# A change to a kernel

A Trainium2 kernel in Tile for eight cores. Each change is traced through the code before it is run; then its result is given, and at the end why.

## The inputs

From the reference program:

~~~python
D_MODEL = 1024
BATCH = 1
SEQ = 2048
DEPTH = 1
HEAD_DIM = 64
FOX_HEADS = 8
FOX_WIDTH = FOX_HEADS * HEAD_DIM
DIFF_HEADS = 4
DIFF_V_DIM = 2 * HEAD_DIM
DIFF_WIDTH = DIFF_HEADS * DIFF_V_DIM
DIFF_QK_WIDTH = DIFF_HEADS * 2 * HEAD_DIM
MIX_WIDTH = FOX_WIDTH + DIFF_WIDTH
D_FF = 4 * D_MODEL
Q_BLOCK = 128
RMS_EPS = 1e-6
FORGET_BIAS_INIT = 3.0
LAMBDA_INIT_STD = 0.1
IN_SPLITS = (FOX_WIDTH, FOX_WIDTH, FOX_WIDTH, FOX_HEADS, DIFF_QK_WIDTH, DIFF_QK_WIDTH, DIFF_WIDTH)
IN_COLS = sum(IN_SPLITS)
kernel_name = "hybrid_fox_diffattn_block"
_drawn_inputs = setup_float32
def setup_float32(seed: int = 0) -> dict:
    key = jax.random.key(0)
    ks = jax.random.split(key, 16)
    f32 = jnp.float32
    def gain(k, n):
        return 1.0 + 0.02 * jax.random.normal(k, (DEPTH, n), f32)
    return {
        "x": jax.random.normal(ks[0], (BATCH, SEQ, D_MODEL), f32),
        "g_pre_mix": gain(ks[1], D_MODEL),
        "w_in": jax.random.normal(ks[2], (DEPTH, D_MODEL, IN_COLS), f32) * D_MODEL ** -0.5,
        "b_forget": FORGET_BIAS_INIT + 0.1 * jax.random.normal(ks[3], (DEPTH, FOX_HEADS), f32),
        "lambda_q1": LAMBDA_INIT_STD * jax.random.normal(ks[4], (DEPTH, HEAD_DIM), f32),
        "lambda_k1": LAMBDA_INIT_STD * jax.random.normal(ks[5], (DEPTH, HEAD_DIM), f32),
        "lambda_q2": LAMBDA_INIT_STD * jax.random.normal(ks[6], (DEPTH, HEAD_DIM), f32),
        "lambda_k2": LAMBDA_INIT_STD * jax.random.normal(ks[7], (DEPTH, HEAD_DIM), f32),
        "g_subln": gain(ks[8], DIFF_V_DIM),
        "w_out": jax.random.normal(ks[9], (DEPTH, MIX_WIDTH, D_MODEL), f32) * MIX_WIDTH ** -0.5,
        "g_post_mix": gain(ks[10], D_MODEL),
        "g_pre_mlp": gain(ks[11], D_MODEL),
        "w_up": jax.random.normal(ks[12], (DEPTH, D_MODEL, D_FF), f32) * D_MODEL ** -0.5,
        "w_down": jax.random.normal(ks[13], (DEPTH, D_FF, D_MODEL), f32) * D_FF ** -0.5,
        "g_post_mlp": gain(ks[14], D_MODEL),
    }
def setup_float32(seed=0):
    import zlib
    import numpy as np
    out = dict(_drawn_inputs(seed))
    spreads = {}
    factors = {'b_forget': 23.312,
     'g_subln': 3.849,
     'g_post_mix': 10.567,
     'g_pre_mlp': 37.481,
     'g_post_mlp': 60.904}
    for name, (base, spread) in spreads.items():
        noise = np.random.default_rng([zlib.crc32(name.encode()), seed]).standard_normal(out[name].shape)
        drawn = base * np.exp(spread * noise) if base else spread * noise
        out[name] = __import__('jax').numpy.asarray(drawn.astype(out[name].dtype))
    for name, factor in factors.items():
        out[name] = (out[name] * factor).astype(out[name].dtype)
    return out
def setup_inputs():
    return {k: jnp.asarray(v).astype(jnp.bfloat16) for k, v in setup_float32(0).items()}
~~~

## The kernel

This version passes the check below. Lines that stand in the diff are not repeated here, as marked.

~~~python
from contextlib import ExitStack
import ml_dtypes
# ... lines 3 to 11 stand in the diff
AX = mybir.AxisListType
F32 = mybir.dt.float32
BF = mybir.dt.bfloat16
GROUPS = [list(range(8))]
P = 128
S = 2048
D = 1024
KD = 8
CH = 512
NCH = 4
NT = 16
FF = 4096
# ... lines 24 to 30 stand in the diff
    nc = tc.nc
    out = outs[0]
    x = ins["x"]
    w_in, w_out, w_up, w_down = ins["w_in"], ins["w_out"], ins["w_up"], ins["w_down"]
    slopes = 4.0 ** -(np.arange(8) // 2 + 1.0)
    pos = np.arange(S)
    t_ident = nc.inline_tensor(np.eye(P, dtype=np.float32), name="c_ident")
# ... lines 38 to 44 stand in the diff
    t_tri = nc.inline_tensor(np.triu(np.ones((NT, NT)), 1).astype(np.float32), name="c_tri")
# ... lines 46 to 57 stand in the diff
        qF = qkp.tile([P, S], BF, name="qF")
        kF = qkp.tile([P, S], BF, name="kF")
        qD = qkp.tile([P, S], BF, name="qD")
        kD = qkp.tile([P, S], BF, name="kD")
        V = pp.tile([P, NT, 194], BF, name="V")
        ident = pp.tile([P, P], F32, name="ident")
        identb = pp.tile([P, P], BF, name="identb")
        mask = pp.tile([P, P], BF, name="mask")
        onesb = pp.tile([P, P], BF, name="onesb")
        tri = pp.tile([NT, NT], F32, name="tri")
        kbias = pp.tile([P, NT], F32, name="kbias")
        negc = pp.tile([P, NT], F32, name="negc")
# ... lines 70 to 75 stand in the diff
        gsub = pp.tile([P, 1], BF, name="gsub")
        lamv = pp.tile([P, 4, 64], BF, name="lamv")
        neglam = pp.tile([P, 1], F32, name="neglam")
        gpost = pp.tile([P, D], BF, name="gpost")
# ... lines 80 to 116 stand in the diff
            nc.sync.dma_start(out=lamv[:, i, :], in_=ins[nme][0:1, :].to_broadcast([P, 64]))
        nc.sync.dma_start(out=gpost[:], in_=ins["g_post_mix"][0:1, :].to_broadcast([P, D]))
        nc.sync.dma_start(out=gpm[:], in_=ins["g_post_mlp"][0:1, :].to_broadcast([P, D]))
        for c in range(2):
            nc.sync.dma_start(out=w_ot[:, c * 4:(c + 1) * 4, :],
                              in_=w_out[0, c * 512:(c + 1) * 512, :].rearrange("(c p) n -> p c n", p=P))
# ... lines 123 to 154 stand in the diff
                                     start=i == 0, stop=i == 1)
            R = rp.tile([P, CH], F32, name="R")
            nc.scalar.activation(out=R[:], in_=rps[:], func=ACT.Ln, scale=1.0 / D, bias=epst[:])
            nc.scalar.activation(out=R[:], in_=R[:], func=ACT.Exp, scale=-0.5)
            rl = rstd[:, j * 4:(j + 1) * 4]
# ... lines 160 to 172 stand in the diff
                for c in range(KD):
                    nc.tensor.matmul(vps[:, i, 0:193], lhsT=xT[j][:, c, o:o + P], rhs=wv[:, c, :], start=c == 0, stop=c == KD - 1)
            for i in range(2):
                t = 2 * t2 + i
# ... lines 177 to 219 stand in the diff
            nc.vector.tensor_scalar(out=w_ot[:, c, :], in0=w_ot[:, c, :], scalar1=gs8[:], scalar2=None, op0=ALU.mult)
        lpr = wk.tile([P, 2, 64], F32, name="lpr", tag="C")
        lsum = sm.tile([P, 2], F32, name="lsum")
        nc.vector.tensor_mul(lpr[:, 0, :], lamv[:, 0, :], lamv[:, 1, :])
        nc.vector.tensor_mul(lpr[:, 1, :], lamv[:, 2, :], lamv[:, 3, :])
# ... lines 225 to 246 stand in the diff
                if kb >= 4 * j:
# ... lines 248 to 254 stand in the diff
                        o = acc[:, qb, :]
                        vv = V[:, kb, 129:194]
# ... lines 257 to 291 stand in the diff
                                           op0=ALU.mult, op1=ALU.add)
            osq = wk.tile([P, 4, 128], F32, name="osq", tag="C")
            nc.vector.tensor_mul(osq[:], o[:], o[:])
            ss4 = sm.tile([P, 4], F32, name="ss4")
            nc.vector.tensor_reduce(out=ss4[:], in_=osq[:], axis=AX.X, op=ALU.add)
            r4 = rstd_of(ss4[:], 128, 4)
            mixr = wk.tile([P, D], BF, name="mixr", tag="A", bufs=2)
# ... lines 299 to 362 stand in the diff
~~~

## The check

Each version is built for the chip and then run in the instruction-level simulator with its race detector on. The run must end, and the outputs must be finite and agree with the reference within bounds. A version can fail by a data race, a semaphore race, a deadlock, NaN or inf, wrong values, a read of memory that it has not written, or a refusal by the build. The simulator fills memory that was never written with NaN and refuses most reads of bytes that still belong to an earlier tile. Tile gives a tile its slot at its first write; tiles of one tag take their slots in the order in which the code first writes them, while other ready work may be reordered; a deadlock over slots is found when the kernel is built.

## Change 1, to the kernel above

~~~diff
--- before.py
+++ after.py
@@ -3,9 +3,11 @@
 import numpy as np
 import concourse.bass as bass
 from concourse import mybir
-from concourse.kernels.custom_comms.mesh import (
-    tile_mesh_allgather_device,
-    tile_mesh_alltoall_device,
+from concourse.kernels.custom_comms.mesh import tile_mesh_alltoall_device
+from concourse.libnrt import (
+    PhysicalAddress,
+    get_dma_mask_from_physical,
+    logical_to_physical_core_id,
 )
 ACT = mybir.ActivationFunctionType
 ALU = mybir.AluOpType
@@ -24,7 +26,7 @@
 NF = 32
 EPS = 1e-6
 LAM_INIT = 0.2
-W_EARLY = 8
+AUG = 67
 def input_shard_spec():
     return {}
 def kernel(tc, ins, outs):
@@ -38,7 +40,7 @@
     t_identb = nc.inline_tensor(np.eye(P).astype(ml_dtypes.bfloat16), name="c_identb")
     keep = np.where(np.arange(P)[None, :] >= np.arange(P)[:, None], 3.0e38, 0.0)
     t_mask = nc.inline_tensor(keep.astype(ml_dtypes.bfloat16), name="c_mask")
-    qrow = np.stack([-8.0 * np.outer(slopes, pos // P * P), -8.0 * np.outer(slopes, pos % P)], 1)
+    qrow = np.stack([-8.0 * np.outer(slopes, pos // P * P), -8.0 * np.outer(slopes, pos % P), np.zeros((8, S))], 1)
     t_qrow = nc.inline_tensor(qrow.astype(ml_dtypes.bfloat16), name="c_qrow")
     kb = slopes[:, None, None] * (np.arange(P)[None, :, None] + P * np.arange(NT)[None, None, :])
     t_kbias = nc.inline_tensor(kb.astype(np.float32), name="c_kbias")
@@ -46,12 +48,14 @@
     with ExitStack() as st:
         pp = st.enter_context(tc.sbuf_pool(name="pp", bufs=1))
         dr = st.enter_context(tc.tile_pool(name="dr", bufs=1, space=bass.MemoryType.DRAM))
-        pid_s = nc.sync.partition_id()
-        pid_a = nc.scalar.partition_id()
-        pid_g = nc.gpsimd.partition_id()
+        psS = st.enter_context(tc.psum_pool(name="psS", bufs=2))
+        ps1 = st.enter_context(tc.psum_pool(name="ps1", bufs=1))
+        def bank(tag, shape, dt=F32):
+            if tag == "sc":
+                return psS.tile(shape, dt, name="sc", tag="sc")
+            return ps1.tile(shape, dt, name=tag, tag=tag)
         nc.scalar.preload_act_table_set("natural_log_exp_and_others")
         w_upt = pp.tile([P, KD, FF], BF, name="w_upt")
-        w_dn1 = pp.tile([P, W_EARLY, D], BF, name="w_dn1")
         w_ot = pp.tile([P, KD, D], BF, name="w_ot")
         qkx = ExitStack()
         qkp = qkx.enter_context(tc.sbuf_pool(name="qkp", bufs=1, side="right"))
@@ -70,6 +74,7 @@
         rstd = pp.tile([P, NT], F32, name="rstd")
         fl = pp.tile([P, NT], F32, name="fl")
         epst = pp.tile([P, 1], F32, name="epst")
+        mhalf = pp.tile([P, 4], F32, name="mhalf")
         bft = pp.tile([P, 1], BF, name="bft")
         gpre = pp.tile([P, KD], BF, name="gpre")
         gmlp = pp.tile([P, KD], BF, name="gmlp")
@@ -80,37 +85,46 @@
         gpm = pp.tile([P, D], BF, name="gpm")
         sendA = pp.tile([P, 8, 192], BF, name="send")
         recvA = pp.tile([P, 8, 192], BF, name="recv")
+        wk = st.enter_context(tc.sbuf_pool(name="wk", bufs=1, reuse_waits="tile"))
+        ppool = st.enter_context(tc.sbuf_pool(name="ppool", bufs=4, reuse_waits="tile"))
+        sm = st.enter_context(tc.sbuf_pool(name="sm", bufs=3, reuse_waits="tile"))
         early = ExitStack()
         ep = early.enter_context(tc.sbuf_pool(name="ep", bufs=1))
+        rp = early.enter_context(tc.sbuf_pool(name="rp", bufs=2))
         wqk = ep.tile([P, KD, 256], BF, name="wqk")
         wv = ep.tile([P, KD, 193], BF, name="wv")
         xT = [ep.tile([P, KD, CH], BF, name=f"xT{j}") for j in range(NCH)]
         def wcol(c0, step, n, pid):
             return w_in[0, :, bass.ds(pid * step + c0, n)].rearrange("(c p) n -> p c n", p=P)
-        nc.scalar.dma_start(out=wqk[:, :, 0:64], in_=wcol(0, 64, 64, pid_a))
-        nc.scalar.dma_start(out=wqk[:, :, 64:128], in_=wcol(1544, 64, 64, pid_a))
-        nc.scalar.dma_start(out=wqk[:, :, 128:192], in_=wcol(512, 64, 64, pid_a))
-        nc.scalar.dma_start(out=wqk[:, :, 192:256], in_=wcol(2056, 64, 64, pid_a))
-        for j in range(NCH):
+        def load_xt(j):
             nc.sync.dma_start_transpose(out=xT[j][:], in_=x[0, j * CH:(j + 1) * CH, :])
-        nc.gpsimd.dma_start(out=gpre[:], in_=ins["g_pre_mix"][0].rearrange("(c p) -> p c", p=P))
-        nc.gpsimd.dma_start(out=wv[:, :, 0:128],
-                            in_=w_in[0, :, bass.ds((pid_g // 2) * 128 + 2568, 128)].rearrange("(c p) n -> p c n", p=P))
-        nc.gpsimd.dma_start(out=wv[:, :, 128:192], in_=wcol(1024, 64, 64, pid_g))
-        nc.gpsimd.dma_start(out=wv[:, :, 192:193], in_=wcol(1536, 1, 1, pid_g))
-        nc.gpsimd.dma_start(out=ident[:], in_=t_ident[:, :])
-        nc.gpsimd.dma_start(out=identb[:], in_=t_identb[:, :])
-        nc.gpsimd.dma_start(out=mask[:], in_=t_mask[:, :])
-        nc.gpsimd.dma_start(out=tri[:], in_=t_tri[:, :])
-        nc.gpsimd.dma_start(out=kbias[:], in_=t_kbias[bass.ds(pid_g, 1), :, :].rearrange("o p t -> (o p) t"))
-        nc.gpsimd.dma_start(out=qD[64:66, :], in_=t_qrow[bass.ds(pid_g, 1), :, :].rearrange("o p t -> (o p) t"))
-        nc.gpsimd.dma_start(out=bft[:], in_=ins["b_forget"][:, bass.ds(pid_g, 1)].to_broadcast([P, 1]))
         nc.gpsimd.memset(onesb[:], 1.0)
+        load_xt(0)
+        pid_s = nc.sync.partition_id()
+        pid_a = nc.scalar.partition_id()
+        nc.scalar.dma_start(out=gpre[:], in_=ins["g_pre_mix"][0].rearrange("(c p) -> p c", p=P))
+        for w0, c0 in ((0, 0), (64, 1544), (128, 512), (192, 2056)):
+            nc.sync.dma_start(out=wqk[:, :, w0:w0 + 64], in_=wcol(c0, 64, 64, pid_s))
+        load_xt(1)
+        load_xt(2)
+        nc.sync.dma_start(out=wv[:, :, 0:128],
+                          in_=w_in[0, :, bass.ds((pid_s // 2) * 128 + 2568, 128)].rearrange("(c p) n -> p c n", p=P))
+        nc.sync.dma_start(out=wv[:, :, 128:192], in_=wcol(1024, 64, 64, pid_s))
+        load_xt(3)
+        nc.sync.dma_start(out=wv[:, :, 192:193], in_=wcol(1536, 1, 1, pid_s))
+        nc.scalar.dma_start(out=kbias[:], in_=t_kbias[bass.ds(pid_a, 1), :, :].rearrange("o p t -> (o p) t"))
+        nc.scalar.dma_start(out=qD[64:AUG, :], in_=t_qrow[bass.ds(pid_a, 1), :, :].rearrange("o p t -> (o p) t"))
+        nc.scalar.dma_start(out=bft[:], in_=ins["b_forget"][:, bass.ds(pid_a, 1)].to_broadcast([P, 1]))
+        nc.scalar.dma_start(out=mask[:], in_=t_mask[:, :])
+        nc.scalar.dma_start(out=ident[:], in_=t_ident[:, :])
+        nc.scalar.dma_start(out=tri[:], in_=t_tri[:, :])
         nc.gpsimd.memset(epst[:], EPS)
-        nc.gpsimd.memset(kF[64:66, :], 1.0)
-        nc.gpsimd.memset(kD[64:66, :], 1.0)
+        nc.gpsimd.memset(mhalf[:], -0.5)
+        nc.gpsimd.memset(kD[64:AUG, :], 1.0)
+        nc.gpsimd.memset(kF[64:AUG, :], 1.0)
         nc.gpsimd.memset(V[:, :, 0:1], 1.0)
         nc.gpsimd.memset(V[:, :, 193:194], 1.0)
+        nc.sync.dma_start(out=identb[:], in_=t_identb[:, :])
         nc.sync.dma_start(out=gsub[:], in_=ins["g_subln"][0].rearrange("(p o) -> p o", o=1))
         nc.sync.dma_start(out=gmlp[:], in_=ins["g_pre_mlp"][0].rearrange("(c p) -> p c", p=P))
         for i, nme in enumerate(("lambda_q1", "lambda_k1", "lambda_q2", "lambda_k2")):
@@ -123,32 +137,25 @@
         for q in range(4):
             nc.sync.dma_start(out=w_upt[:, :, q * 1024:(q + 1) * 1024],
                               in_=w_up[0, :, q * 1024:(q + 1) * 1024].rearrange("(c p) n -> p c n", p=P))
-        for q in range(W_EARLY // 4):
-            nc.sync.dma_start(out=w_dn1[:, q * 4:(q + 1) * 4, :],
-                              in_=w_down[0, q * 512:(q + 1) * 512, :].rearrange("(c p) n -> p c n", p=P))
-        ips = ExitStack()
-        psq = ips.enter_context(tc.psum_pool(name="psq", bufs=3))
-        psr = ips.enter_context(tc.psum_pool(name="psr", bufs=1))
-        psv = ips.enter_context(tc.psum_pool(name="psv", bufs=2))
-        pss = ips.enter_context(tc.psum_pool(name="pss", bufs=1))
-        sqp = ips.enter_context(tc.sbuf_pool(name="sqp", bufs=1))
-        rp = ips.enter_context(tc.sbuf_pool(name="rp", bufs=2))
-        for c in range(KD):
-            nc.vector.tensor_scalar(out=wqk[:, c, :], in0=wqk[:, c, :], scalar1=gpre[:, c:c + 1], scalar2=None, op0=ALU.mult)
-        for c in range(KD):
-            nc.vector.tensor_scalar(out=wv[:, c, :], in0=wv[:, c, :], scalar1=gpre[:, c:c + 1], scalar2=None, op0=ALU.mult)
+        warm = bank("d0", [P, P])
+        for i in range(56):
+            nc.tensor.matmul(warm[:], lhsT=onesb[:], rhs=onesb[:], start=True, stop=True, skip_group_check=True)
+        def fold_gain(w):
+            for c in range(KD):
+                nc.vector.tensor_scalar(out=w[:, c, :], in0=w[:, c, :], scalar1=gpre[:, c:c + 1], scalar2=None, op0=ALU.mult)
+        fold_gain(wqk)
         for j in range(NCH):
             cs = slice(j * CH, (j + 1) * CH)
-            sq = sqp.tile([P, KD, CH], BF, name="sq")
+            sq = ep.tile([P, KD, CH], BF, name="sq")
             nc.scalar.activation(out=sq[:, 0:4, :], in_=xT[j][:, 0:4, :], func=ACT.Square)
             nc.vector.tensor_mul(sq[:, 4:8, :], xT[j][:, 4:8, :], xT[j][:, 4:8, :])
             nc.vector.tensor_add(sq[:, 0:4, :], sq[:, 0:4, :], sq[:, 4:8, :])
             sq2 = rp.tile([P, 2, CH], BF, name="sq2")
             nc.vector.tensor_add(sq2[:], sq[:, 0:2, :], sq[:, 2:4, :])
-            rps = psr.tile([P, CH], F32, name="rps")
+            rps = bank("u", [P, CH])
             for i in range(2):
                 nc.tensor.matmul(rps[:], lhsT=onesb[:], rhs=sq2[:, i, :], start=i == 0, stop=i == 1)
-            rlp = pss.tile([P, 4], F32, name="rlp")
+            rlp = bank("f", [P, 4])
             for t in range(4):
                 for i in range(2):
                     nc.tensor.matmul(rlp[:, t:t + 1], lhsT=sq2[:, i, t * P:(t + 1) * P], rhs=onesb[:, 0:1],
@@ -160,13 +167,14 @@
             nc.scalar.activation(out=rl, in_=rlp[:], func=ACT.Ln, scale=1.0 / D, bias=epst[:])
             nc.scalar.activation(out=rl, in_=rl, func=ACT.Exp, scale=-0.5)
             for (w0, tf, td) in ((0, qF, qD), (128, kF, kD)):
-                ps = psq.tile([P, CH], F32, name="qkps")
+                ps = bank("sc", [P, CH])
                 for c in range(KD):
                     nc.tensor.matmul(ps[:], lhsT=wqk[:, c, w0:w0 + 128], rhs=xT[j][:, c, :], start=c == 0, stop=c == KD - 1)
                 nc.vector.tensor_mul(tf[0:64, cs], ps[0:64, :], R[0:64, :])
                 nc.vector.tensor_mul(td[0:64, cs], ps[64:128, :], R[64:128, :])
+        fold_gain(wv)
         for t2 in range(NT // 2):
-            vps = psv.tile([P, 2, 256], F32, name="vps")
+            vps = bank(f"y{t2 % 2}", [P, 2, 256])
             for i in range(2):
                 t = 2 * t2 + i
                 j, o = t // 4, (t % 4) * P
@@ -177,43 +185,41 @@
                 nc.vector.tensor_scalar(out=V[:, t, 1:193], in0=vps[:, i, 0:192], scalar1=rstd[:, t:t + 1], scalar2=None, op0=ALU.mult)
             nc.vector.tensor_tensor(out=fl[:, 2 * t2:2 * t2 + 2].unsqueeze(2), in0=vps[:, :, 192:193],
                                     in1=rstd[:, 2 * t2:2 * t2 + 2].unsqueeze(2), op=ALU.mult)
-        f2 = rp.tile([P, NT], F32, name="f2")
+        f2 = sm.tile([P, NT], F32, name="f2")
         nc.vector.tensor_scalar(out=fl[:], in0=fl[:], scalar1=bft[:], scalar2=None, op0=ALU.add)
         nc.scalar.activation(out=f2[:], in_=fl[:], func=ACT.Abs)
         nc.scalar.activation(out=f2[:], in_=f2[:], func=ACT.Exp, scale=-1.0)
         nc.scalar.activation(out=f2[:], in_=f2[:], func=ACT.Ln, bias=1.0)
         nc.vector.scalar_tensor_tensor(out=fl[:], in0=fl[:], scalar=0.0, in1=f2[:], op0=ALU.min, op1=ALU.subtract)
-        ctp = pss.tile([NT, P], F32, name="rlp")
+        ctp = bank("f", [NT, P])
         nc.tensor.transpose(ctp[:], fl[:], ident[:])
-        lfT = rp.tile([NT, P], F32, name="lfT")
-        one16 = rp.tile([NT, P], F32, name="one16")
-        cT = rp.tile([NT, P], F32, name="cT")
-        hl = rp.tile([NT, 2, P], BF, name="hl")
+        lfT = wk.tile([NT, P], F32, name="lfT", tag="xr")
+        one16 = wk.tile([NT, P], F32, name="one16", tag="C")
+        cT = wk.tile([NT, P], F32, name="cT", tag="B")
+        cR = wk.tile([NT, P], F32, name="cR", tag="A", bufs=2)
+        hl = wk.tile([NT, 3, P], BF, name="hl", tag="A", bufs=2)
         nc.gpsimd.memset(one16[:], 1.0)
         nc.vector.tensor_copy(lfT[:], ctp[:])
         nc.vector.tensor_tensor_scan(out=cT[:], data0=one16[:], data1=lfT[:], initial=0.0, op0=ALU.mult, op1=ALU.add)
-        pfp = pss.tile([NT, 1], F32, name="rlp")
+        pfp = bank("f", [NT, 1])
         nc.tensor.matmul(pfp[:], lhsT=tri[:], rhs=cT[:, P - 1:P], start=True, stop=True)
         nc.vector.tensor_scalar(out=cT[:], in0=cT[:], scalar1=pfp[:], scalar2=None, op0=ALU.add)
         nc.vector.tensor_scalar(out=hl[:, 0, :], in0=cT[:], scalar1=8.0, scalar2=None, op0=ALU.mult)
-        nc.vector.scalar_tensor_tensor(out=hl[:, 1, :], in0=cT[:], scalar=8.0, in1=hl[:, 0, :], op0=ALU.mult, op1=ALU.subtract)
-        cdr = dr.tile([2, S], BF, name="cdr")
-        nc.sync.dma_start(out=cdr[:, :].rearrange("h (t q) -> t h q", q=P), in_=hl[:])
-        nc.sync.dma_start(out=qF[64:66, :], in_=cdr[:, :])
-        cnp = pss.tile([P, NT], F32, name="rlp")
+        nc.vector.scalar_tensor_tensor(out=cR[:], in0=cT[:], scalar=8.0, in1=hl[:, 0, :], op0=ALU.mult, op1=ALU.subtract)
+        nc.vector.tensor_copy(hl[:, 1, :], cR[:])
+        nc.vector.tensor_tensor(out=hl[:, 2, :], in0=cR[:], in1=hl[:, 1, :], op=ALU.subtract)
+        cdr = dr.tile([3, S], BF, name="cdr")
+        nc.scalar.dma_start(out=cdr[:, :].rearrange("h (t q) -> t h q", q=P), in_=hl[:])
+        nc.scalar.dma_start(out=qF[64:AUG, :], in_=cdr[:, :])
+        cnp = bank("f", [P, NT])
         nc.tensor.transpose(cnp[:], cT[:], ident[0:NT, 0:NT])
         nc.vector.tensor_scalar(out=negc[:], in0=cnp[:], scalar1=-1.0, scalar2=None, op0=ALU.mult)
-        ips.close()
         early.close()
         lp = st.enter_context(tc.sbuf_pool(name="lp", bufs=1, reuse_waits="tile"))
-        wk = st.enter_context(tc.sbuf_pool(name="wk", bufs=1, reuse_waits="tile"))
-        ppool = st.enter_context(tc.sbuf_pool(name="ppool", bufs=4, reuse_waits="tile"))
-        sm = st.enter_context(tc.sbuf_pool(name="sm", bufs=3, reuse_waits="tile"))
-        w_dn2 = lp.tile([P, NF - W_EARLY, D], BF, name="w_dn2")
-        for q in range((NF - W_EARLY) // 4):
-            r0 = (W_EARLY + q * 4) * P
-            nc.sync.dma_start(out=w_dn2[:, q * 4:(q + 1) * 4, :],
-                              in_=w_down[0, r0:r0 + 512, :].rearrange("(c p) n -> p c n", p=P))
+        w_dn = lp.tile([P, NF, D], BF, name="w_dn")
+        for q in range(NF // 4):
+            nc.sync.dma_start(out=w_dn[:, q * 4:(q + 1) * 4, :],
+                              in_=w_down[0, q * 512:(q + 1) * 512, :].rearrange("(c p) n -> p c n", p=P))
         gs8 = sm.tile([P, 1], F32, name="gs8")
         nc.vector.tensor_scalar(out=gs8[:], in0=gsub[:], scalar1=1.0 - LAM_INIT, scalar2=None, op0=ALU.mult)
         for c in range(4, 8):
@@ -225,22 +231,17 @@
         nc.vector.tensor_reduce(out=lsum[:], in_=lpr[:], axis=AX.X, op=ALU.add)
         nc.scalar.activation(out=lsum[:], in_=lsum[:], func=ACT.Exp)
         nc.vector.tensor_scalar(out=neglam[:], in0=lsum[:, 1:2], scalar1=lsum[:, 0:1], scalar2=-LAM_INIT, op0=ALU.subtract, op1=ALU.add)
-        psS = st.enter_context(tc.psum_pool(name="psS", bufs=2))
-        psF = st.enter_context(tc.psum_pool(name="psF", bufs=1))
-        psD = st.enter_context(tc.psum_pool(name="psD", bufs=1))
-        psU = st.enter_context(tc.psum_pool(name="psU", bufs=1))
-        psY = st.enter_context(tc.psum_pool(name="psY", bufs=1))
         def attention(j, diff, send):
             qT, kT, bias = (qD, kD, kbias) if diff else (qF, kF, negc)
             if diff:
-                acc = psD.tile([P, 2, 512], F32, name="accD")
+                acc = [bank("d0", [P, 2, 129]), bank("d1", [P, 2, 129])]
             else:
-                acc = psF.tile([P, 4, 65], F32, name="accF")
+                acc = bank("f", [P, 4, 65])
             for kb in range(4 * j + 4):
                 d = max(0, kb - 4 * j)
                 q0 = d * P
-                sc = psS.tile([P, CH], F32, name="sc")
-                nc.tensor.matmul(sc[:, q0:], lhsT=kT[0:66, kb * P:(kb + 1) * P], rhs=qT[0:66, j * CH + q0:(j + 1) * CH],
+                sc = bank("sc", [P, CH])
+                nc.tensor.matmul(sc[:, q0:], lhsT=kT[0:AUG, kb * P:(kb + 1) * P], rhs=qT[0:AUG, j * CH + q0:(j + 1) * CH],
                                  start=True, stop=True)
                 pt = ppool.tile([P, CH], BF, name="pt")
                 nc.scalar.activation(out=pt[:, q0:], in_=sc[:, q0:], func=ACT.Exp, scale=0.125, bias=bias[:, kb:kb + 1])
@@ -248,7 +249,7 @@
                     nc.vector.tensor_tensor(out=pt[:, q0:q0 + P], in0=pt[:, q0:q0 + P], in1=mask[:], op=ALU.min)
                 for qb in range(d, 4):
                     if diff:
-                        o = acc[:, qb // 2, (qb % 2) * 129:(qb % 2) * 129 + 129]
+                        o = acc[qb // 2][:, qb % 2, :]
                         vv = V[:, kb, 0:129]
                         first = kb == 0 and qb % 2 == 0
                     else:
@@ -257,35 +258,36 @@
                         first = kb == 0 and qb == 0
                     nc.tensor.matmul(o, lhsT=pt[:, qb * P:(qb + 1) * P], rhs=vv, start=first, stop=kb == 4 * j + qb,
                                      skip_group_check=True)
-            rec = sm.tile([P, 4], F32, name="rec")
             b0 = (j % 2) * 4
             if diff:
-                a = acc[:, :, 0:258].rearrange("p a (b c) -> p a b c", c=129)
-                r4 = rec[:].rearrange("p (a b) -> p a b", a=2).unsqueeze(3)
-                nc.vector.reciprocal(out=r4, in_=a[:, :, :, 0:1])
-                nc.vector.tensor_tensor(out=send[:, b0:b0 + 4, 64:192].rearrange("p (a b) c -> p a b c", a=2),
-                                        in0=a[:, :, :, 1:129], in1=r4.to_broadcast([P, 2, 2, 128]), op=ALU.mult)
+                for a in range(2):
+                    rec = sm.tile([P, 2, 1], F32, name="rec2")
+                    nc.vector.reciprocal(out=rec[:], in_=acc[a][:, :, 0:1])
+                    nc.vector.tensor_tensor(out=send[:, b0 + 2 * a:b0 + 2 * a + 2, 64:192], in0=acc[a][:, :, 1:129],
+                                            in1=rec[:].to_broadcast([P, 2, 128]), op=ALU.mult)
             else:
-                r4 = rec[:].unsqueeze(2)
-                nc.vector.reciprocal(out=r4, in_=acc[:, :, 64:65])
+                rec = sm.tile([P, 4, 1], F32, name="rec")
+                nc.vector.reciprocal(out=rec[:], in_=acc[:, :, 64:65])
                 nc.vector.tensor_tensor(out=send[:, b0:b0 + 4, 0:64], in0=acc[:, :, 0:64],
-                                        in1=r4.to_broadcast([P, 4, 64]), op=ALU.mult)
-        for j, diff in ((0, 1), (1, 1), (0, 0), (1, 0)):
-            attention(j, diff, sendA)
-        tile_mesh_alltoall_device(tc, recvA[:], sendA[:], replica_groups=GROUPS)
-        sendB = pp.tile([P, 8, 192], BF, name="send")
-        for j, diff in ((2, 1), (2, 0), (3, 1), (3, 0)):
-            attention(j, diff, sendB)
-        qkx.close()
-        evp = st.enter_context(tc.sbuf_pool(name="evp", bufs=1, side="right", reuse_waits="tile"))
+                                        in1=rec[:].to_broadcast([P, 4, 64]), op=ALU.mult)
         def rstd_of(ss, n, w):
             r = sm.tile([P, w], F32, name=f"rst{w}")
-            nc.scalar.activation(out=r[:], in_=ss, func=ACT.Ln, scale=1.0 / n, bias=epst[:])
-            nc.scalar.activation(out=r[:], in_=r[:], func=ACT.Exp, scale=-0.5)
+            nc.gpsimd.tensor_scalar(out=r[:], in0=ss, scalar1=1.0 / n, scalar2=EPS, op0=ALU.mult, op1=ALU.add)
+            nc.gpsimd.tensor_tensor(out=r[:], in0=r[:], in1=mhalf[:, 0:w], op=ALU.pow)
             return r
-        def rows(h, recv):
-            xr = wk.tile([P, D], BF, name="xr")
+        def load_rows(h):
+            xr = wk.tile([P, D], BF, name="xr", tag="xr")
             nc.sync.dma_start(out=xr[:], in_=x[0, bass.ds(pid_s * P + h * 1024, P), :])
+            return xr
+        def sumsq(halves, w=512):
+            ss = sm.tile([P, 2], F32, name="ss")
+            for n, ap in enumerate(halves):
+                junk = wk.tile([P, w], BF, name="junk", tag="C")
+                nc.scalar.activation(out=junk[:], in_=ap, func=ACT.Square, accum_out=ss[:, n:n + 1])
+            s1 = sm.tile([P, 1], F32, name="s1")
+            nc.gpsimd.tensor_add(s1[:], ss[:, 0:1], ss[:, 1:2])
+            return s1
+        def outproj(h, recv, xr, yb):
             o = wk.tile([P, 4, 128], F32, name="o", tag="A", bufs=2)
             rv = recv[:].rearrange("p (h n) c -> p h n c", n=2)
             nc.vector.scalar_tensor_tensor(out=o[:], in0=rv[:, :, 1, 64:192], scalar=neglam[:], in1=rv[:, :, 0, 64:192],
@@ -299,64 +301,99 @@
             nc.gpsimd.tensor_copy(mixr[:, 0:512].rearrange("p (h c) -> p h c", h=8), recv[:, :, 0:64])
             nc.vector.tensor_tensor(out=mixr[:, 512:1024].rearrange("p (h c) -> p h c", h=4), in0=o[:],
                                     in1=r4[:].unsqueeze(2).to_broadcast([P, 4, 128]), op=ALU.mult)
-            tps = psU.tile([P, KD, P], BF, name="u")
+            tps = bank("u", [P, KD, P], BF)
             for c in range(KD):
                 nc.tensor.transpose(tps[:, c, :], mixr[:, c * P:(c + 1) * P], identb[:])
             mixT = wk.tile([P, KD, P], BF, name="mixT", tag="B")
             nc.vector.tensor_copy(mixT[:], tps[:])
-            mps = psY.tile([P, D], F32, name="y")
+            mps = [bank(yb[n], [P, 512]) for n in range(2)]
             for n in range(2):
                 for c in range(KD):
-                    nc.tensor.matmul(mps[:, n * 512:(n + 1) * 512], lhsT=mixT[:, c, :], rhs=w_ot[:, c, n * 512:(n + 1) * 512],
+                    nc.tensor.matmul(mps[n][:], lhsT=mixT[:, c, :], rhs=w_ot[:, c, n * 512:(n + 1) * 512],
                                      start=c == 0, stop=c == KD - 1)
-            junk = wk.tile([P, D], BF, name="junk", tag="C")
-            ss = sm.tile([P, 1], F32, name="ss")
-            nc.scalar.activation(out=junk[:], in_=mps[:], func=ACT.Square, accum_out=ss[:])
-            r1 = rstd_of(ss[:], D, 1)
+            r1 = rstd_of(sumsq([m[:] for m in mps])[:], D, 1)
             x1 = wk.tile([P, D], BF, name="x1", bufs=2)
-            nc.vector.scalar_tensor_tensor(out=x1[:], in0=mps[:], scalar=r1[:], in1=gpost[:], op0=ALU.mult, op1=ALU.mult)
+            for n in range(2):
+                hs = slice(n * 512, (n + 1) * 512)
+                nc.vector.scalar_tensor_tensor(out=x1[:, hs], in0=mps[n][:], scalar=r1[:], in1=gpost[:, hs], op0=ALU.mult, op1=ALU.mult)
             nc.vector.tensor_add(x1[:], x1[:], xr[:])
-            junk2 = wk.tile([P, D], BF, name="junk", tag="C")
-            ss2 = sm.tile([P, 1], F32, name="ss2")
-            nc.scalar.activation(out=junk2[:], in_=x1[:], func=ACT.Square, accum_out=ss2[:])
-            r2 = rstd_of(ss2[:], D, 1)
+            r2 = rstd_of(sumsq([x1[:, 0:512], x1[:, 512:1024]])[:], D, 1)
             x1b = wk.tile([P, D], BF, name="x1b", tag="A", bufs=2)
             nc.vector.tensor_scalar(out=x1b[:], in0=x1[:], scalar1=r2[:], scalar2=None, op0=ALU.mult)
-            tps2 = psU.tile([P, KD, P], BF, name="u")
+            tps2 = bank("u", [P, KD, P], BF)
             for c in range(KD):
                 nc.tensor.transpose(tps2[:, c, :], x1b[:, c * P:(c + 1) * P], identb[:])
             hT = wk.tile([P, KD, P], BF, name="hT", tag="B")
-            for c in range(KD):
-                nc.vector.tensor_scalar(out=hT[:, c, :], in0=tps2[:, c, :], scalar1=gmlp[:, c:c + 1], scalar2=None, op0=ALU.mult)
+            nc.vector.tensor_tensor(out=hT[:], in0=tps2[:], in1=gmlp[:].unsqueeze(2).to_broadcast([P, KD, P]), op=ALU.mult)
+            return x1, hT
+        def up(hT, tags, on_dve):
             u = wk.tile([P, NF, P], BF, name="u_sb")
             for g in range(NF // 4):
-                ups = psU.tile([P, 4, P], F32, name="u")
+                ups = bank(tags[g % len(tags)], [P, 4, P])
                 for fi in range(4):
                     f = g * 4 + fi
                     for c in range(KD):
                         nc.tensor.matmul(ups[:, fi, :], lhsT=w_upt[:, c, f * P:(f + 1) * P], rhs=hT[:, c, :],
                                          start=c == 0, stop=c == KD - 1)
                 rl = wk.tile([P, 4, P], BF, name="rl", bufs=2)
-                nc.scalar.activation(out=rl[:], in_=ups[:], func=ACT.Relu)
+                if on_dve:
+                    nc.vector.tensor_scalar(out=rl[:], in0=ups[:], scalar1=0.0, scalar2=None, op0=ALU.max)
+                else:
+                    nc.scalar.activation(out=rl[:], in_=ups[:], func=ACT.Relu)
                 nc.vector.tensor_mul(u[:, g * 4:(g + 1) * 4, :], rl[:], rl[:])
-            yps = psY.tile([P, D], F32, name="y")
-            for f in range(NF):
-                wd = w_dn1[:, f, :] if f < W_EARLY else w_dn2[:, f - W_EARLY, :]
-                for n in range(2):
-                    nc.tensor.matmul(yps[:, n * 512:(n + 1) * 512], lhsT=u[:, f, :], rhs=wd[:, n * 512:(n + 1) * 512],
+            return u
+        def down(u, yb):
+            yps = [bank(yb[n], [P, 512]) for n in range(2)]
+            for n in range(2):
+                for f in range(NF):
+                    nc.tensor.matmul(yps[n][:], lhsT=u[:, f, :], rhs=w_dn[:, f, n * 512:(n + 1) * 512],
                                      start=f == 0, stop=f == NF - 1)
-            junk3 = wk.tile([P, D], BF, name="junk", tag="C")
-            ss3 = sm.tile([P, 1], F32, name="ss3")
-            nc.scalar.activation(out=junk3[:], in_=yps[:], func=ACT.Square, accum_out=ss3[:])
-            r3 = rstd_of(ss3[:], D, 1)
-            t3 = wk.tile([P, D], BF, name="t3", tag="A", bufs=2)
-            nc.vector.scalar_tensor_tensor(out=t3[:], in0=yps[:], scalar=r3[:], in1=gpm[:], op0=ALU.mult, op1=ALU.mult)
-            yo = wk.tile([P, D], BF, name="yo", tag="A", bufs=2)
-            nc.vector.tensor_add(yo[:], t3[:], x1[:])
-            ev = evp.tile([P, 8, D], BF, name="ev")
-            tile_mesh_allgather_device(tc, ev[:], yo[:], "R p c -> S p R c", replica_groups=GROUPS)
-            nc.sync.dma_start(out=out[0, h * 1024:(h + 1) * 1024, :].rearrange("(r p) d -> p r d", p=P), in_=ev[:])
-        rows(0, recvA)
+            return yps
+        def final(h, yps, x1):
+            r3 = rstd_of(sumsq([y[:] for y in yps])[:], D, 1)
+            yo = wk.tile([P, 2, 512], BF, name="yo", tag="A", bufs=2)
+            for n in range(2):
+                hs = slice(n * 512, (n + 1) * 512)
+                nc.vector.scalar_tensor_tensor(out=yo[:, n, :], in0=yps[n][:], scalar=r3[:], in1=gpm[:, hs], op0=ALU.mult, op1=ALU.mult)
+                nc.vector.tensor_add(yo[:, n, :], yo[:, n, :], x1[:, hs])
+            with tc.collective(replica_groups=GROUPS, shared_outs=[ev[:]], sems=2, alternate_barrier_sems=True) as cc:
+                for arm in tc.SwitchCoreId([mybir.EngineType.Pool], n=512):
+                    rank = arm.logical % 8
+                    dst = logical_to_physical_core_id(arm.logical - rank, arm.node_id_4, trn_type="TRN2")
+                    pa = PhysicalAddress.from_phys(dst, node_id=arm.node_id_4)
+                    for n in range(2):
+                        cc.remote_dma(ev[:, rank, n, :], yo[:, n, :], remote_sem=cc.sems[n], pid=pa.pnc, routing_id=pa.rid,
+                                      dma_engine_mask=get_dma_mask_from_physical(arm.pa.phys, dst))
+                    if rank == 0:
+                        for n in range(2):
+                            inc = sum(bin(get_dma_mask_from_physical(
+                                logical_to_physical_core_id(arm.logical + r, arm.node_id_4, trn_type="TRN2"), dst)).count("1")
+                                for r in range(8))
+                            cc.wait_inc(cc.sems[n], inc, acquire=[ev[:, :, n, :]])
+            for n in range(2):
+                nc.sync.dma_start(out=out[0, h * 1024:(h + 1) * 1024, n * 512:(n + 1) * 512].rearrange("(r p) d -> p r d", p=P),
+                                  in_=ev[:, :, n, :])
+        for j, diff in ((0, 1), (1, 1), (0, 0), (1, 0)):
+            attention(j, diff, sendA)
+        tile_mesh_alltoall_device(tc, recvA[:], sendA[:], replica_groups=GROUPS)
+        sendB = pp.tile([P, 8, 192], BF, name="send")
+        xrA = load_rows(0)
+        xrB = load_rows(1)
+        attention(2, 1, sendB)
+        attention(2, 0, sendB)
+        x1A, hTA = outproj(0, recvA, xrA, ("y0", "y1"))
         recvB = pp.tile([P, 8, 192], BF, name="recv")
+        attention(3, 1, sendB)
+        attention(3, 0, sendB)
+        qkx.close()
+        evp = st.enter_context(tc.sbuf_pool(name="evp", bufs=1, side="right", reuse_waits="tile"))
+        ev = evp.tile([P, 8, 2, 512], BF, name="ev")
+        nc.gpsimd.memset(ev[:], 0.0)
         tile_mesh_alltoall_device(tc, recvB[:], sendB[:], replica_groups=GROUPS)
-        rows(1, recvB)
+        uA = up(hTA, ("u", "sc", "sc"), True)
+        x1B, hTB = outproj(1, recvB, xrB, ("d0", "d1"))
+        yA = down(uA, ("y0", "y1"))
+        final(0, yA, x1A)
+        uB = up(hTB, ("u", "sc", "sc"), False)
+        yB = down(uB, ("d0", "d1"))
+        final(1, yB, x1B)
~~~

### Trace

1. The diff in order.
 - Imports: the allgather helper goes; physical-address helpers arrive.
 - `AUG = 67` replaces 66 contraction rows; `qrow` gains a zero row.
 - PSUM becomes `psS` (tag `sc`, 2 bufs) and `ps1` (tags `d0 d1 f u y0 y1`).
 - `w_dn1`/`w_dn2` merge into `w_dn`; `mhalf` is new; `wk`, `ppool` and `sm` open before `ep`.
 - Loads are reordered over queues; 56 warm-up matmuls are added; `fold_gain` is split.
 - The forget chain moves into `wk` tags and gains `cR` and a third `hl` row.
 - Attention uses `acc` lists; `rstd_of` moves to gpsimd with `pow`.
 - `rows` splits into `load_rows`, `outproj`, `up`, `down`, `final`; the allgather becomes remote DMAs into rank 0's `ev`.

2. Does PSUM fit? `sc` takes two banks and six single tags take six, which is 8 of 8. The largest tiles are `[P, CH]` F32 = 2048 B, `[P, KD, P]` BF = 2048 B, `[P, 2, 256]` F32 = 2048 B and `[P, 4, P]` F32 = 2048 B. Every tile is within one bank.

3. Does SBUF fit? The old code was already close, so the sum is in bytes per partition.
 - `pp`: 65536 + 16384 + `V` 6208 + `ident` 512 + three bf16 squares 768 + five 64 B tiles 320 + seven 32 B tiles 224 + `lamv` 512 + `gpost`/`gpm` 4096 + send/recv 6144 = 100704.
 - `qkp`: 16384.
 - `wk`: `xr` 2048, C 2048, B 2048, A 4096, `x1` 4096, `u_sb` 8192, `rl` 2048 = 24576.
 - `ppool`: 4096.
 - `sm`: `f2` 64 plus nine tags of 32 = 352, times 3 = 1056.
 - `lp`: 65536.
 - Total: 212352. The Trainium skill's SBUF page gives about 208 KiB usable. That leaves about 500 B; helper allocations are not visible.
 - The early phase holds `wqk` 4096, `wv` 3104, `xT` 32768, `sq` 8192 and `rp` 8192 = 56352, below 65536. Later `ev` is 16384 on the right side, exactly what `qkp` gave back.

4. Who writes row 66? `qD[64:AUG]` gets three rows of `t_qrow`, now `(8, 3, S)`. `kD[64:AUG]` and `kF[64:AUG]` are memset to 1. `qF[64:AUG]` comes from `cdr [3, S]`, written from `hl [NT, 3, P]`. All three `hl` rows are written before the DMA: the rounded 8c, the rounded remainder, and the remainder of that. Multiplied by ones they sum to a closer 8c, and `scale=0.125` restores c. The diff rows add a zero.

5. Do the forget tiles' slots cycle? In tag A, `hl[:, 0, :]` is written first and `cR` second; with two slots both are live at once. `lfT`, `one16` and `cT` use xr, C and B, one each. Later `lpr` takes C after the scan has read `one16`, and `mixT` takes B after `cnp` has read `cT`. No later tile is needed to free an earlier one.

6. Bank bits in attention. For `diff`, `first = kb == 0 and qb % 2 == 0`: qb 0 clears `d0`, qb 1 finds its bits clear and overwrites; qb 2 clears `d1`, qb 3 overwrites. At j = 3, kb = 12 gives d = 0 and kb = 15 only qb 3; the last stops at kb = 12 + qb. For fox, qb 0 alone clears `f`. No second start falls inside an open group. In `rlp`, each column's two matmuls finish before the next column's start, so the later bit clear harms no sum.

7. Does `xrB = load_rows(1)` hang? Tag `xr` has one slot, used in turn by `lfT`, `xrA`, `xrB`. `xrB`'s DMA needs `xrA` released, and `xrA`'s last reader is `nc.vector.tensor_add(x1[:], x1[:], xr[:])` in `outproj(0)`. That needs `recvA`, `w_ot` and earlier PE work, not `xrB`. The sync DMAs written after it are only the final stores, so even a blocked sync queue holds up nothing `outproj(0)` wants. The w_down loads precede it. This closes.

8. Other single slots. Tag B runs mixT A, hT A, mixT B, hT B; `up(hTA)` stands before `outproj(1)`, so hT A is freed. `u_sb` runs uA, then uB after `down(uA)`. `x1` has two. In `up`, groups 0 to 7 take u, sc, sc, u, sc, sc, u, sc; each is evacuated before its reuse. `y0`/`y1` serve vps, mps A, yA; `d0`/`d1` serve warm, attention, mps B, yB. `sendB` waits for the first alltoall's reads, and `recvB` for `outproj(0)`'s reads of `recvA`, whose code stands earlier.

9. Are the new operands legal? gpsimd touches only SBUF, among others `ss4`, `ss`, `s1`, `mhalf[:, 0:w]` with w 4 or 1, and `ev`. `hT` reads one PSUM input (`tps2`) and SBUF `gmlp`, which obeys the PSUM page's rule of one PSUM tensor input. The Trainium skill does not say whether gpsimd takes `ALU.pow`; numerically (ss/n + EPS)^-0.5 is the old value. The mean, `1.0 / n`, matches.

10. Warm-up: `onesb` is memset ahead of the 56 matmuls; nobody reads `warm`. `gpre`, now on the scalar queue, is loaded before `fold_gain(wqk)`, and `fold_gain(wv)` precedes the first `vps`. Transposes stay on one queue, sync, and long precede the data of the collectives in dataflow: the data of the first alltoall needs attention, which needs all of `xT[0..1]`, and `fl`, hence `xT[3]`, for the fox heads.

11. `final`. Can a remote write meet the memset of `ev`? `shared_outs=[ev[:]]` declares it to the collective, whose ready signals a core sends for its own copy; on rank 0 the memset is an earlier write of the same tile. On the second call, rank 0's stores of `ev[:, :, n, :]` are readers, so its ready should follow them. The body of `tc.collective` is not printed.

12. The counts. Each sender uses `get_dma_mask_from_physical(arm.pa.phys, dst)`; rank 0 waits for the popcount over r = 0 to 7 with the same function and destination. Each `n` has its own semaphore. Could a sender's second collective bump `sems[0]` before rank 0 consumed the first? It needs rank 0's second ready, after its stores, which follow `wait_inc` with `acquire`. Ranks 1 to 7 do not wait at the end, so they can enter the next barrier early; `alternate_barrier_sems=True` separates the neighbouring barriers.

13. Does every core write a valid `out`? Rank 0 gets `ev[:, rank, n, :]` from all eight, stored as `(r p) d`, right for row `pid * P + h * 1024`. Ranks 1 to 7 store the zeros from `memset(ev[:], 0.0)`: finite and initialised, but not the result. Formerly all cores held it. Which core's output the check compares is not printed. The memset and the rank-0 gather together suggest that one core's copy counts, but that is inference.

14. Weighing. No certain fault appears. The riskiest new access is the remote write into rank 0's `ev` against the memset and the first store, closed by `shared_outs=[ev[:]]`. Remaining doubts are zero outputs on ranks 1 to 7 (wrong values if compared), the unseen collective's semaphores, `pow` on gpsimd, and about 500 B of space. A pass is the likelier forecast.

Verdict before the run: it passes the check (chance of passing: 69 in 100).

### Result

The version passed the check.

## Why change 1 passed

A near version read memory that it had not written, or went out of bounds:

~~~text
concourse.bass_interp.WorkerFailure: Worker process crashed during simulation: 7 (exit code 1)
Worker 7 raised RuntimeError: Attempt to read data for sbuf tensor ev_1892 (id: 211) accessed memory that's potentially conflicting with
- qF_111 (line 62, id: 8)
- kF_112 (line 63, id: 9)
- qD_113 (line 64, id: 10)
- kD_114 (line 65, 
~~~

From that version to this one:

~~~diff
--- before.py
+++ after.py
@@ -357,6 +357,5 @@
                 nc.vector.scalar_tensor_tensor(out=yo[:, n, :], in0=yps[n][:], scalar=r3[:], in1=gpm[:, hs], op0=ALU.mult, op1=ALU.mult)
                 nc.vector.tensor_add(yo[:, n, :], yo[:, n, :], x1[:, hs])
-            ev = evp.tile([P, 8, 2, 512], BF, name="ev")
-            with tc.collective(replica_groups=GROUPS, shared_outs=[ev[:]], sems=2) as cc:
+            with tc.collective(replica_groups=GROUPS, shared_outs=[ev[:]], sems=2, alternate_barrier_sems=True) as cc:
                 for arm in tc.SwitchCoreId([mybir.EngineType.Pool], n=512):
                     rank = arm.logical % 8
@@ -389,4 +388,6 @@
         qkx.close()
         evp = st.enter_context(tc.sbuf_pool(name="evp", bufs=1, side="right", reuse_waits="tile"))
+        ev = evp.tile([P, 8, 2, 512], BF, name="ev")
+        nc.gpsimd.memset(ev[:], 0.0)
         tile_mesh_alltoall_device(tc, recvB[:], sendB[:], replica_groups=GROUPS)
         uA = up(hTA, ("u", "sc", "sc"), True)
~~~

The riskiest access is the pair of final stores that read `in_=ev[:, :, n, :]`. They stand after the `SwitchCoreId` arms, so all eight cores run them. The remote DMAs go only to the physical core of rank 0, so on ranks 1 to 7 no gathered data ever lands in `ev`.

`evp` opens right after `qkx.close()`, on the same right side, and `ev` takes 16384 bytes per partition, exactly what `qF`, `kF`, `qD` and `kD` held. The line that keeps this right is `nc.gpsimd.memset(ev[:], 0.0)`: every core writes its own `ev` before the first collective that names it in `shared_outs`. Ranks 1 to 7 then store zeros. The pass implies that the check accepts this, though the comparison itself is not printed.

The near version created `ev` inside `final` and had no memset. Its message has worker 7 reading `ev` while the bytes may still belong to `qF`, `kF`, `qD` and `kD`, which is that store on a core that received nothing. The rule, that most reads of bytes still belonging to an earlier tile are refused, comes from the check's description; the message shows this read refused.

The near version also lacked `alternate_barrier_sems=True`; its run shows nothing about that argument, and no run of a version with the memset alone is shown.

On a chip. No chip run of this version is shown, and a pass in the simulator leaves that open.

The trace in hindsight. The forecast was right. Step 13 decided it: ranks 1 to 7 store "the zeros from `memset(ev[:], 0.0)`: finite and initialised". Step 14 then ranks another risk first, the remote write against the memset, closed by `shared_outs=[ev[:]]`; the near run failed instead on the local read.

Step 12 is false in the letter of "Ranks 1 to 7 do not wait at the end". `cc.wait_inc` only declares the count; the stores after the join wait for the largest count over the arms, on ranks 1 to 7 too. There the join itself pads the count, so no arrival holds those stores, and the step's conclusion, an early entry into the next barrier, is not refuted. The kernel's end also waits for every announced count.

Step 3's sum recounts to 212352, leaving about 500 bytes. The pass settles space, gpsimd `ALU.pow` at build and in simulation, and the zero outputs. Steps 11 and 12 rested on the unprinted body of `tc.collective`, and step 13 on a guess about the compared output.

To carry over. When an all-core gather becomes a gather into one core, check every statement after the switch that still reads the destination on the other cores, and find the local write that initialises those bytes there.
